# A change to a kernel

A Trainium2 kernel in Tile. Each change is traced through the code before it is run; then its result is given, and at the end why.

## The inputs

From the reference program:

~~~python
D_MODEL = 1024
BATCH = 1
SEQ = 256
DEPTH = 1
HEAD_DIM = 64
A_Q_HEADS = 8
A_KV_HEADS = 2
A_GROUP = A_Q_HEADS // A_KV_HEADS
B_HEADS = 4
B_V_DIM = 2 * HEAD_DIM
A_Q = A_Q_HEADS * HEAD_DIM
A_KV = A_KV_HEADS * HEAD_DIM
B_QK = B_HEADS * 2 * HEAD_DIM
B_V = B_HEADS * B_V_DIM
MIX_WIDTH = A_Q + B_V
IN_WIDTH = A_Q + 2 * A_KV + 2 * B_QK + B_V
D_FF = 4 * D_MODEL
GRID_W = 64
ROPE_THETA = 10000.0
REL_BUCKETS = 32
REL_MAX_DIST = 128
Q_BLOCK = 128
EPS = 1e-6
D_FF_2 = 2816
MLSTM_HEADS = 4
MLSTM_DQK = 128
MLSTM_DV = 256
MLSTM_CHUNK = 64
CONV_WIDTH = 4
FOX_HEADS = 16
FOX_DH = 64
FOX_BLOCK = 128
N_MOD = 9
MLSTM_QK = MLSTM_HEADS * MLSTM_DQK
MLSTM_V = MLSTM_HEADS * MLSTM_DV
FOX_W = FOX_HEADS * FOX_DH
MIX_SPLITS = (MLSTM_QK, MLSTM_QK, MLSTM_V, MLSTM_V, MLSTM_HEADS, MLSTM_HEADS, FOX_W, FOX_W, FOX_W, FOX_HEADS, D_MODEL, D_MODEL)
MIX_WIDTH_2 = 2 * MLSTM_QK + 2 * MLSTM_V + 2 * MLSTM_HEADS + 3 * FOX_W + FOX_HEADS + 2 * D_MODEL
def setup_inputs(seed=0):
    out = dict(first_inputs(seed))
    for name, value in second_inputs(seed + 1).items():
        if name != "x":
            out[name + "_2"] = value
    return out
def setup_inputs(seed=0):
    import zlib
    import numpy as np
    out = dict(_drawn_inputs(seed))
    spreads = {}
    factors = {'a_q_norm_g': 8.0,
     'a_k_norm_g': 8.0,
     'lambda_k1': 187.904,
     'lambda_q2': 7.536,
     'lambda_k2': 8.0,
     'b_ada_2': 6.011,
     'ffn1_norm_g_2': 8.0,
     'mix_norm_g_2': 8.0,
     'conv_w_2': 19.656,
     'conv_b_2': 200.0,
     'mlstm_norm_g_2': 55.491,
     'fox_q_norm_g_2': 8.0,
     'fox_k_norm_g_2': 8.0,
     'ffn2_norm_g_2': 8.0,
     'lambda_q1': 64.0}
    for name, (base, spread) in spreads.items():
        noise = np.random.default_rng([zlib.crc32(name.encode()), seed]).standard_normal(out[name].shape)
        drawn = base * np.exp(spread * noise) if base else spread * noise
        out[name] = __import__('jax').numpy.asarray(drawn.astype(out[name].dtype))
    for name, factor in factors.items():
        out[name] = (out[name] * factor).astype(out[name].dtype)
    return out
~~~

## The kernel

This version passes the check below. Parts that the changes do not touch are left out, as marked.

~~~python
import math
from collections import deque
from contextlib import ExitStack
import numpy as np
import concourse.bass as bass
import concourse.tile as tile
from concourse import bass_isa, mybir
from concourse._compat import with_exitstack
F32 = mybir.dt.float32
F32R = mybir.dt.float32r
BF16 = mybir.dt.bfloat16
AF = mybir.ActivationFunctionType
ALU = mybir.AluOpType
AX = mybir.AxisListType.X
PSUM = bass.MemoryType.PSUM
EPS = 1e-6
NEG = -3.0e38
P = 128
D = 1024
S = 256
FF2 = 2816
LAM0 = 0.8 - 0.6 * math.exp(0.0)
def constants():
    inv = (1.0 / (np.float32(10000.0) ** (np.arange(0, 32, 2, dtype=np.float32) / np.float32(32)))).astype(np.float32)
    pos = np.arange(S)
    ang = [(p.astype(np.float32)[:, None] * inv[None, :]).astype(np.float32) for p in (pos // 64, pos % 64)]
    cos, sin = [np.cos(a) for a in ang], [np.sin(a) for a in ang]
    rope_c = np.concatenate([cos[0], cos[0], cos[1], cos[1]], axis=1).astype(np.float32)
    rope_s = np.concatenate([-sin[0], sin[0], -sin[1], sin[1]], axis=1).astype(np.float32)
    rel = np.arange(-255, 257)
    n = np.abs(rel)
    bucket = np.where(n < 8, n, 8 + sum((n >= t).astype(int) for t in (12, 16, 23, 32, 46, 64, 91))) + 16 * (rel > 0)
    onehot = np.zeros((32, 512), np.float32)
    onehot[bucket, np.arange(512)] = 1.0
    onehot = np.concatenate([(onehot.view(np.uint32) >> 16).astype(np.uint16).view(np.float32)] * 3, axis=0)
    i = np.arange(P)
    ident = np.eye(P, dtype=np.float32)
    mask_q = np.where(i[None, :] > i[:, None], NEG, 0.0).astype(np.float32)
    sel = np.zeros((P, 32), np.float32)
    for part in range(3):
        for h in range(16):
            sel[32 * part + h, h] = 1.0
            sel[32 * part + h, 16 + h] = -1.0
    packed = np.concatenate([mask_q, np.ascontiguousarray(mask_q.T), sel], axis=1)
    rope = np.concatenate([rope_c[:P], rope_c[P:], rope_s[:P], rope_s[P:]], axis=1)
    return {"ident": ident, "packed": np.ascontiguousarray(packed), "rope": np.ascontiguousarray(rope), "onehot": onehot}
def layout(a):
    two = lambda v: np.concatenate([v, v], axis=-1).reshape(-1, P)
    rows = [two(a["b_q_norm_g"]), two(a["b_k_norm_g"])]
    rows += [np.reshape(v, (-1, P)) for v in (
        a["b_subln_g"], a["c_2"], a["conv_w_2"], a["conv_b_2"], a["b_mix_2"][:, :1024], a["fox_q_norm_g_2"], a["fox_k_norm_g_2"],
        a["attn_norm_g"], a["mlp_norm_g"])]
    gates, zero = [slice(6152, 6168), slice(3072, 3076), slice(3076, 3080)], lambda v, n: np.zeros(v.shape[:-1] + (n,), np.float32)
    apart = lambda v: np.concatenate([v[..., gates[0]], zero(v, 16), v[..., gates[1]], zero(v, 28), v[..., gates[2]]], axis=-1)
    b = apart(a["b_mix_2"])
    rows.append(np.concatenate([b, zero(b, P - N_GATE)], axis=-1))
    row = [a[n] for n in ("a_q_norm_g", "a_k_norm_g", "lambda_q1", "lambda_k1", "lambda_q2", "lambda_k2")]
    return {
        "rows": np.concatenate(rows, axis=0),
        "row": np.concatenate(row, axis=1),
        "gate_w": np.ascontiguousarray(apart(a["w_mix_2"])[0]),
    }
R_BQ, R_BK, R_SUB, R_C, R_CW, R_CB, R_MIX, R_FQ, R_FK, R_GA, R_GM, R_GB, N_ROWS = 0, 1, 2, 3, 11, 43, 51, 59, 67, 75, 83, 91, 92
O_AQ, O_LAM, N_ROW = 0, 128, 384
N_GATE = 68
C_MQ, C_MT, C_SEL, C_WIDTH = 0, 128, 256, 288
C_RC, C_RS = 0, 128
class Stream:
    RAW, HL = 7, 6
    def __init__(self, tc, pool):
        self.tc, self.nc, self.pool = tc, tc.nc, pool
        self.uses = deque()
        self.last = None
        self.items = []
        self.raw = {}
        self.out = {}
        self.n_load = self.n_split = 0
        self.live = 0
    def add(self, w, k, c0, n, use=None, eng="vector", room=None):
        self.items.append((w, k, c0, n, use, eng, room))
        return len(self.items) - 1
    def load_to(self, i):
        while self.n_load < min(i, len(self.items)):
            w, k, c0, n = self.items[self.n_load][:4]
            r = self.pool.tile([P, 2, 512], F32, tag="raw", name=f"raw{self.n_load}", bufs=self.RAW)
            if n == 1024:
                self.nc.sync.dma_start(r.rearrange("p a c -> p (a c)"), w[k * P : (k + 1) * P, c0 : c0 + n])
            else:
                self.nc.sync.dma_start(r[:, :, :n], w[k * P : (k + 2) * P, c0 : c0 + n].rearrange("(k p) c -> p k c", p=P))
            self.raw[self.n_load] = r
            self.n_load += 1
    def split_to(self, i):
        nc = self.nc
        while self.n_split < min(i, len(self.items)):
            j = self.n_split
            w, k, c0, n, use, eng, room = self.items[j]
            if use is None and room is None and self.live == self.HL:
                break
            self.load_to((self.uses[0][0] if self.uses else j) + self.RAW)
            r = self.raw.pop(j)
            if use is not None:
                self.uses.append((j, use, (r, k, c0, n)))
            else:
                if room is None:
                    hi = self.pool.tile([P, 2, 512], F32R, tag="hi", name=f"hi{j}", bufs=self.HL)
                    lo = self.pool.tile([P, 2, 512], F32R, tag="lo", name=f"lo{j}", bufs=self.HL)
                    self.live += 1
                else:
                    hi, lo = room()
                nc.scalar.activation(hi[:, :, :n], r[:, :, :n], AF.Copy)
                l = getattr(nc, eng).tensor_tensor(lo[:, :, :n], r[:, :, :n], hi[:, :, :n].bitcast(F32), ALU.subtract)
                if eng == "vector":
                    self.last = j, l.ins
                self.out[j] = (hi, lo)
            self.n_split += 1
            self.use_to(self.last[0] - 1)
        self.load_to((self.uses[0][0] if self.uses else self.n_split) + self.RAW)
    def use_to(self, i):
        while self.uses and self.uses[0][0] < i:
            with self.tc.issue_after(self.last[1]):
                _, use, piece = self.uses.popleft()
                use(*piece)
    def need(self, items):
        self.split_to(items[-1] + 1)
        assert self.n_split > items[-1]
    def done(self, items):
        for i in items:
            del self.out[i]
            if self.items[i][6] is None:
                self.live -= 1
@with_exitstack
def body(ctx: ExitStack, tc: tile.TileContext, a: dict, out: bass.AP):
    nc = tc.nc
    W = {k: v[0] for k, v in a.items() if k in _INS and k != "rel_bias"}
    const = ctx.enter_context(tc.tile_pool(name="const", bufs=1))
    wp = ctx.enter_context(tc.tile_pool(name="wp", bufs=1))
    big = ctx.enter_context(tc.tile_pool(name="big", bufs=10))
    modp = ctx.enter_context(tc.tile_pool(name="modp", bufs=4))
    scr = ctx.enter_context(tc.tile_pool(name="scr", bufs=3))
    sml = ctx.enter_context(tc.tile_pool(name="sml", bufs=4))
    dram = ctx.enter_context(tc.tile_pool(name="dram", bufs=1, space=bass.MemoryType.DRAM))
    phase = ExitStack()
    ph = phase.enter_context(tc.tile_pool(name="phase1", bufs=1))
    psum = ctx.enter_context(tc.tile_pool(name="psum", bufs=1, space=PSUM))
    count, in_phase1, flex_free, in_fox = [0, 0], [True], [True], [False]
    def bank(tag, bufs, dt=F32):
        return psum.tile([P, 512], dt, tag=tag, name=tag, bufs=bufs)
    def acc():
        count[0] += 1
        return bank("flex", 1) if not (in_phase1[0] or in_fox[0]) and count[0] % 4 == 0 else bank("acc", 3)
    def aux(dt=F32):
        count[1] += 1
        return bank("flex", 1, dt) if flex_free[0] and count[1] % 5 == 0 else bank("aux", 4, dt)
    def bigt(shape, dt=F32, name="big"):
        return big.tile(shape, dt, tag="big", name=name)
    def s512(name="s512", bufs=7, dt=F32):
        return scr.tile([P, 512], dt, tag="s512", name=name, bufs=bufs)
    def small(n, name="small"):
        return sml.tile([P, n], F32, tag=f"small{n}", name=name, bufs=6)
    def table(name):
        return tc.keep_in_program_order(nc.scalar.preload_act_table_set(name)).ins
    EXP, SILU, SIGM = "natural_log_exp_and_others", "silu_and_others", "sigmoid_and_others"
    table(EXP)
    x = const.tile([P, 2, D], F32, name="x")
    rows = s512("rows")[:, :P]
    nc.sync.dma_start(rows[:N_ROWS, :], a["rows"])
    ident = const.tile([P, P], F32, name="ident")
    nc.sync.dma_start(ident, a["ident"])
    ones = const.tile([P, P], F32, name="ones")
    nc.gpsimd.memset(ones, 1.0)
    psr = aux()
    for _ in range(7):
        nc.tensor.matmul(psr[:, :P], ones, ones, start=True, stop=True)
    for half in range(2):
        nc.sync.dma_start(x[:, 0, half * 512 : (half + 1) * 512], W["x"][0:P, half * 512 : (half + 1) * 512])
    def bcast(name):
        g = modp.tile([P, D], F32, tag="gB", name=name, bufs=1)
        nc.sync.dma_start(g, W[name].partition_broadcast(P))
        return g
    st = Stream(tc, wp)
    def chunk_items(w, k0, k1, c0, n, pool=(), rooms={}):
        return [st.add(w, k, c0, n, None, "gpsimd" if (k - k0) // 2 in pool else "vector", rooms.get(k)) for k in range(k0, k1, 2)]
    mha = const.tile([P, 16], F32, name="mha")
    nc.vector.memset(mha, -0.5)
    epsc = const.tile([P, 1], F32, name="epsc")
    nc.vector.memset(epsc, EPS)
    def rsq(out_, in_, n):
        nc.gpsimd.tensor_tensor(out_, in_, mha[:, :n], ALU.pow)
    def rsqn(out_, in_, n, eps=None):
        nc.scalar.activation(out_, in_, AF.Ln, bias=epsc if eps is None else eps)
        nc.scalar.activation(out_, out_, AF.Exp, scale=-0.5)
        q = small(8, "newton")[:, :n]
        nc.vector.scalar_tensor_tensor(q, in_, EPS if eps is None else eps, out_, ALU.add, ALU.mult)
        nc.vector.scalar_tensor_tensor(q, q, -0.5, out_, ALU.mult, ALU.mult)
        nc.vector.scalar_tensor_tensor(out_, q, 1.5, out_, ALU.add, ALU.mult)
    def block(ps, xh, xl, k0, items, t, n, first, last, done=None, c0=0):
        nk = 2 * len(items)
        for i, it in enumerate(items):
            hi, lo = st.out[it]
            for j in range(2):
                k = k0 + 2 * i + j
                h, l = xh(k, t), xl(k, t)
                f = first and i == 0 and j == 0
                z = last and 2 * i + j == nk - 1
                nc.tensor.matmul(ps[:, c0:n], h, hi[:, j, c0:n], start=f, stop=False)
                nc.tensor.matmul(ps[:, c0:n], h, lo[:, j, c0:n], start=False, stop=False)
                nc.tensor.matmul(ps[:, c0:n], l, hi[:, j, c0:n], start=False, stop=z)
        if done is None:
            done = t == 1
        if done:
            st.done(items)
    def operand(name, blocks=8):
        return [bigt([P, 4, 2, S], F32R, name) for _ in range(0, blocks, 4)]
    def views(X):
        return (lambda k, t: X[k // 4][:, k % 4, 0, t * P : (t + 1) * P]), (lambda k, t: X[k // 4][:, k % 4, 1, t * P : (t + 1) * P])
    later = deque()
    def flush(keep=0):
        while len(later) > keep:
            later.popleft()()
    def chunk(xv, items, n, evac, ahead=4, even=False):
        st.need(items)
        for t in range(2):
            ps = acc()
            if t == 0:
                st.split_to(items[-1] + 1 + ahead)
            half = (len(items) + 1) // 2
            block(ps, *xv, 0, items[:half], t, n, True, False)
            if even:
                st.split_to(items[-1] + 1 + ahead)
            yield
            block(ps, *xv, 2 * half, items[half:], t, n, False, True)
            if even:
                st.split_to(items[-1] + 1 + ahead)
            flush()
            evac(t, ps)
            yield
    def across(X, items, n, evac, ahead=4):
        st.need(items)
        for h in range(n // S):
            ps = acc()
            if h == 0:
                st.split_to(items[-1] + 1 + ahead)
            for k in range(2 * len(items)):
                hi, lo = st.out[items[k // 2]]
                xh, xl = X[k // 4][:, k % 4, 0, :], X[k // 4][:, k % 4, 1, :]
                for b in range(2):
                    c = slice((2 * h + b) * P, (2 * h + b + 1) * P)
                    stand(ps[:, b * S : (b + 1) * S], hi[:, k % 2, c], lo[:, k % 2, c], xh, xl, k == b == 0, k == 7)
                if k == 3:
                    yield
            if h == n // S - 1:
                st.done(items)
            flush()
            evac(h, ps)
            yield
    def stand(ps, h, l, xh, xl, first, last):
        nc.tensor.matmul(ps, h, xh, start=first, stop=False, skip_group_check=True)
        nc.tensor.matmul(ps, l, xh, start=False, stop=False, skip_group_check=True)
        nc.tensor.matmul(ps, h, xl, start=False, stop=last, skip_group_check=True)
    def hl(src, X, k0):
        dh, dl = [X[k0 // 4][:, k0 % 4 : k0 % 4 + 2, i, :] for i in range(2)]
        v = src.rearrange("p (b q) -> p b q", b=2)
        nc.scalar.activation(dh, v, AF.Copy)
        nc.vector.tensor_tensor(dl, v, dh.bitcast(F32), ALU.subtract)
    closing = []
    def opening(xv, i0, n0, ev0, i1, n1, ev1):
        st.need(i0)
        norm(0)
        p00 = acc()
        block(p00, *xv, 0, i0, 0, n0, True, True)
        ev0(0, p00)
        st.split_to(i1[1] + 1)
        p10 = acc()
        block(p10, *xv, 0, i1[:2], 0, n1, True, False)
        norm(1)
        p01 = acc()
        block(p01, *xv, 0, i0, 1, n0, True, True)
        if closing:
            st.need(i1)
        flush()
        ev0(1, p01)
        st.need(i1)
        block(p10, *xv, 4, i1[2:], 0, n1, False, True)
        flush()
        ev1(0, p10)
        st.split_to(i1[-1] + 3)
        p11 = acc()
        block(p11, *xv, 0, i1, 1, n1, True, True)
        flush()
        ev1(1, p11)
        while closing:
            closing.pop().close()
        st.split_to(i1[-1] + 5)
    def run(g):
        for _ in g:
            pass
    def norm(t):
        norms.pop(t, lambda: None)()
    filler = deque()
    def fill(n=1):
        for _ in range(n):
            while filler:
                try:
                    next(filler[0])
                    break
                except StopIteration:
                    filler.popleft()
    def drain():
        while filler:
            fill()
    def to_hl(src, X, k0, t, nb=4, g=None):
        ps = aux()
        for b in range(nb):
            nc.tensor.transpose(ps[:, b * P : (b + 1) * P], src[:, b * P : (b + 1) * P], ident)
        v = ps[:, : nb * P].rearrange("p (b q) -> p b q", q=P)
        dh, dl = [X[k0 // 4][:, k0 % 4 : k0 % 4 + nb, i, t * P : (t + 1) * P] for i in range(2)]
        if g is None:
            nc.scalar.activation(dh, v, AF.Copy)
            nc.vector.tensor_tensor(dl, v, dh.bitcast(F32), ALU.subtract)
        else:
            nc.scalar.activation(dh, v, AF.Identity, bias=0.0, scale=g)
            nc.vector.scalar_tensor_tensor(dl, v, g, dh.bitcast(F32), ALU.mult, ALU.subtract)
    ssq = {}
    def sumsq(t, half):
        if half == 0:
            ssq[t] = small(2, "ssq")
        junk = s512("junk")
        nc.scalar.activation(junk, x[:, t, half * 512 : (half + 1) * 512], AF.Square, scale=1.0 / 32.0, accum_out=ssq[t][:, half : half + 1])
    def var_of(t):
        v = small(1, "var")
        nc.vector.tensor_scalar(v, ssq[t][:, 0:1], ssq[t][:, 1:2], EPS, ALU.add, ALU.add)
        return v
    def rstd_of(t):
        v = var_of(t)
        r = small(1, "rstd")
        rsq(r, v, 1)
        return r
    us = {}
    def xgain(t, half, g):
        us[t, half] = s512("u")
        c = slice(half * 512, (half + 1) * 512)
        nc.vector.tensor_tensor(us[t, half], x[:, t, c], g[:, c], ALU.mult)
    def xnorm(t, sh, X):
        r = rstd_of(t)
        for half in range(2):
            nc.vector.scalar_tensor_tensor(us[t, half], us[t, half], r, sh[:, half * 512 : (half + 1) * 512], ALU.mult, ALU.add)
        def pe():
            for half in range(2):
                to_hl(us[t, half], X, 4 * half, t)
        return pe
    def gained(t, half, g, X):
        ps = aux()
        for b in range(4):
            nc.tensor.transpose(ps[:, b * P : (b + 1) * P], x[:, t, (4 * half + b) * P : (4 * half + b + 1) * P], ident)
        dh, dl = [X[half][:, :, i, t * P : (t + 1) * P] for i in range(2)]
        v = s512("xg").rearrange("p (b q) -> p b q", b=4)
        gain = cols[:, g + 4 * half : g + 4 * half + 4].unsqueeze(2).to_broadcast([P, 4, P])
        nc.vector.tensor_tensor(v, ps.rearrange("p (b q) -> p b q", b=4), gain, ALU.mult)
        nc.scalar.activation(dh, v, AF.Copy)
        nc.vector.tensor_tensor(dl, v, dh.bitcast(F32), ALU.subtract)
    def head_norm(src, nh, hd, dst, eps=None, each=None, r=None):
# ... lines 362 to 366 left out
        if r is None:
            r = small(8, "rs")
        if each is not None:
            nc.vector.tensor_tensor(m[:, :nh], m[:, :nh], each[:, :nh], ALU.add)
            rsq(r[:, :nh], m[:, :nh], nh)
        else:
            rsqn(r[:, :nh], m[:, :nh], nh, eps)
        if dst is None:
# ... lines 375 to 383 left out
    onesr = const.tile([P, P], F32R, name="onesr")
    nc.scalar.activation(onesr, ones, AF.Copy)
    def ada_items(m):
        def use(r, k, c0, n):
            if k == 0:
                mod[m] = modp.tile([P, D], F32, tag="mod", name=f"mod{m}")
# ... lines 390 to 393 left out
            if k < 7:
                return
            g = bcast(("ffn1_norm_g_2", "mix_norm_g_2", "ffn2_norm_g_2")[m // 3]) if m % 3 == 1 else None
            for o in (0, 512):
                hi, lo = s512("mhi", dt=F32R), s512("mlo", dt=F32R)
# ... lines 399 to 403 left out
                if g is None:
                    nc.scalar.activation(v[:, o : o + 512], ps, AF.Copy)
                else:
                    nc.vector.scalar_tensor_tensor(v[:, o : o + 512], ps, 1.0, g[:, o : o + 512], ALU.add, ALU.mult)
        return [(W["w_ada_2"], k, m * D, D, use) for k in range(8)]
    def add_ada(lst, n):
        for _ in range(n):
            if lst:
                st.add(*lst.pop(0))
    def spread(lst, w):
        t, n = sum(w), len(lst)
        at = iter([n * sum(w[: i + 1]) // t for i in range(len(w))])
        return lambda: add_ada(lst, next(at) - (n - len(lst)))
    ada = ada_items(0) + ada_items(1) + ada_items(2)
    cdef = {
# ... lines 419 to 422 left out
    def room_big():
        r = bigt([P, 2, 2, 512], F32R, "wbig")
        return r[:, 0], r[:, 1]
    def room_ph():
        r = ph.tile([P, 2, 2, 512], F32R, name="wph")
        return r[:, 0], r[:, 1]
    it_wo = []
    for kh, rooms in ((0, [room_big, room_big, room_ph]), (4, [])):
        it_wo.append([])
        for n in range(2):
            own = {k: rooms.pop(0) for k in (kh, kh + 2) if rooms}
            it_wo[-1].append(chunk_items(W["w_out"], kh, kh + 4, n * 512, 512, (), own))
        add_ada(ada, 1)
    def down_items(w, groups, last, nxt, n_rooms):
        its = []
        for k0, k1 in groups:
            its.append((k0, []))
            for n in range(2):
                its[-1][1].append(chunk_items(w, k0, k1, n * 512, 512))
                nxt()
        free = [room_big] * n_rooms
        fin = []
        for n in range(2):
            fin.append(chunk_items(w, *last, n * 512, 512, (), {k: free.pop() for k in range(*last, 2) if free}))
        return its, (last[0], fin)
    def ffn_items(w_i, w_o, nxt):
        its = []
        for c in range(6):
            n = 512 if c < 5 else 256
            ia = chunk_items(w_i, 0, 8, c * 512, n)
            nxt()
            ib = chunk_items(w_i, 0, 8, FF2 + c * 512, n)
            nxt()
            its.append((ia, ib, n))
        return its, down_items(w_o, ((0, 8), (8, 16)), (16, 22), nxt, 6)
# ... lines 458 to 475 left out
    for its, w in ((it_bb, "w_branch_b_2"), (it_ba, "w_branch_a_2")):
        for n in range(2):
            its.append(chunk_items(W[w], 0, 8, n * 512, 512))
            if w[-3] == "b" and n == 1:
                nxt()
    it_wo2, free = [], [room_big] * 2
# ... lines 482 to 487 left out
    rb = const.tile([32, 4], F32, name="rb")
    nc.sync.dma_start(rb, a["rel_bias"])
    norms = {}
    X = operand("X")
    xv = views(X)
    nc.tensor.transpose(psr[:, :N_ROWS], rows[:N_ROWS, :], ident[:N_ROWS, :N_ROWS])
    cols = const.tile([P, N_ROWS], F32, name="cols")
    nc.vector.tensor_copy(cols, psr[:, :N_ROWS])
    for t in range(2):
        for half in range(2):
            gained(t, half, R_GA, X)
        st.split_to(2 * t + 2)
    r1, e1 = const.tile([P, 2], F32, name="r1"), const.tile([P, 2], F32, name="e1")
    for t in range(2):
# ... lines 502 to 506 left out
    gq8 = const.tile([P, 9], F32, name="gq8")
# ... lines 508 to 510 left out
    gsub = const.tile([P, 1], F32, name="gsub")
    nc.vector.tensor_scalar(gsub, cols[:, R_SUB : R_SUB + 1], 1.0 - LAM0, None, ALU.mult)
    def col(r, i):
        return cols[:, r + i : r + i + 1]
# ... lines 515 to 519 left out
    rc = ph.tile([P, 2, 2, 64], F32, name="rc")
    rs = ph.tile([P, 2, 2, 64], F32, name="rs")
    gsw = ph.tile([P, 2, 64], F32, name="gsw")
# ... lines 523 to 525 left out
    for t in range(2):
        for w in range(2):
            f = 0.125 if w == 0 else 1.0
            for dst, o, g in ((rc, C_RC, gq), (rs, C_RS, gsw)):
                nc.vector.scalar_tensor_tensor(
                    dst[:, t, w, :], rope_t[:, o + t * 64 : o + (t + 1) * 64], f, g[:, w, :], ALU.mult, ALU.mult
                )
    nlam = const.tile([P, 1], F32, name="nlam")
    lt = ph.tile([P, 2, 64], F32, name="lt")
    ls = const.tile([P, 2], F32, name="ls")
# ... lines 536 to 540 left out
    va = ph.tile([P, 2, P], F32, name="va")
    kaT = ph.tile([P, S], F32, name="kaT")
# ... lines 543 to 557 left out
    def ev_kava(t, ps):
        nc.scalar.activation(va[:, t, :], ps[:, 128:256], AF.Identity, bias=0.0, scale=r1[:, t : t + 1])
        kn, kr = s512("kn"), s512("kr")
        head_norm(ps[:, :128], 2, 64, kn[:, :128], eps=e1[:, t : t + 1])
        rope(kn[:, :128].rearrange("p (h d) -> p h d", d=64), t, 1, 2, kr[:, :128].rearrange("p (g j d) -> p g j d", g=1, d=64))
        def pe():
            p2 = aux()
            nc.tensor.transpose(p2[:, :P], kr[:, :P], ident)
            nc.scalar.activation(kaT[:, t * P : (t + 1) * P], p2[:, :P], AF.Copy)
        later.append(pe)
    qaT = bigt([P, 4, S], F32, "qaT")
    rq = ph.tile([P, 2, 8], F32, name="rq")
# ... lines 570 to 575 left out
        head_norm(ps, 8, 64, None, eps=e1[:, t : t + 1], r=rq[:, t, :])
        def pe():
            p2 = aux()
            for b in range(4):
                nc.tensor.transpose(p2[:, b * P : (b + 1) * P], qr[:, b * P : (b + 1) * P], ident)
            nc.scalar.activation(qaT[:, :, t * P : (t + 1) * P], p2.rearrange("p (b q) -> p b q", q=P), AF.Copy)
# ... lines 582 to 586 left out
        def f(t, ps):
            kn = s512("kn")
            head_norm(ps, 8, 64, kn, eps=e1[:, t : t + 1])
            def pe():
                p2 = acc()
                for b in range(4):
                    nc.tensor.transpose(p2[:, b * P : (b + 1) * P], kn[:, b * P : (b + 1) * P], ident)
                nc.scalar.activation(
                    dst[:, :, t * P : (t + 1) * P], p2.rearrange("p (b q) -> p b q", q=P), AF.Identity, bias=0.0, scale=g
                )
            later.append(pe)
        return f
    def ev_vb(t, ps):
        nc.scalar.activation(vb[:, t, :], ps, AF.Identity, bias=0.0, scale=r1[:, t : t + 1])
    MX = operand("MX")
    mv = views(MX)
    def pipelined(units, stages):
        n, m = len(units), len(stages)
        for i in range(n + m - 1):
            for s in range(m):
                u = i - s
                if 0 <= u < n:
                    stages[s](units[u])
            fill()
    class Gqa:
        def __init__(self):
            self.pv, self.rec, self.ex, self.exT, self.sm, self.oa = {}, {}, {}, {}, {}, {}
# ... lines 614 to 638 left out
        def ratios(self, u):
            qt, jp = u
            for g, sm in enumerate(self.sm.pop(u)):
                nc.vector.reciprocal(self.rec[qt][:, 4 * g + 2 * jp : 4 * g + 2 * jp + 2], sm)
        def trans(self, u):
            self.exT[u] = []
            for e in self.ex.pop(u):
                p2 = aux()
                for b in range(4):
                    nc.tensor.transpose(p2[:, b * P : (b + 1) * P], e[:, b * P : (b + 1) * P], ident)
                eT = s512("eT")
                nc.scalar.activation(eT, p2, AF.Copy)
                self.exT[u].append(eT)
        def values(self, u):
            qt, jp = u
            if jp == 0:
                self.pv[qt] = acc()
            for g, eT in enumerate(self.exT.pop(u)):
                for i in range(2):
                    h = 4 * g + 2 * jp + i
                    for kt in range(2):
                        nc.tensor.matmul(
                            self.pv[qt][:, h * 64 : (h + 1) * 64], eT[:, (2 * i + kt) * P : (2 * i + kt + 1) * P],
                            va[:, kt, g * 64 : (g + 1) * 64], start=kt == 0, stop=kt == 1,
                        )
        def norm(self, qt):
            self.oa[qt] = s512("oa")
            nc.vector.tensor_tensor(
                self.oa[qt].rearrange("p (h d) -> p h d", d=64), self.pv[qt].rearrange("p (h d) -> p h d", d=64),
                self.rec[qt].unsqueeze(2).to_broadcast([P, 8, 64]), ALU.mult,
            )
        def out(self, qt):
            to_hl(self.oa.pop(qt), MX, 0, qt)
    class Diff:
        def __init__(self):
            self.pv, self.at, self.atT, self.rec, self.sm, self.rs, self.ob = {}, {}, {}, {}, {}, {}, {}
# ... lines 675 to 681 left out
            for i in range(2):
                h = 2 * hp + i
                for c in range(2):
                    nc.tensor.matmul(
                        pss[c][:, i * S : (i + 1) * S], qbT[c * 64 : (c + 1) * 64, h, qt * P : (qt + 1) * P],
                        kbT[c * 64 : (c + 1) * 64, h, :], start=True, stop=True,
                    )
            for c in range(2):
                s.append(s512("s"))
                nc.vector.tensor_tensor(
                    s[c].rearrange("p (h k) -> p h k", h=2), pss[c].rearrange("p (h k) -> p h k", h=2),
                    bias[:, 2 * hp : 2 * hp + 2, qt, :], ALU.add,
                )
                nc.vector.tensor_reduce(nm[:, 2 * c : 2 * c + 2], s[c].rearrange("p (h k) -> p h k", h=2), AX, ALU.max, negate=True)
                for i in range(2):
                    z = 2 * c + i
                    nc.scalar.activation(
                        s[c][:, i * S : (i + 1) * S], s[c][:, i * S : (i + 1) * S], AF.Exp, bias=nm[:, z : z + 1], accum_out=sm[:, z : z + 1]
                    )
            self.at[u], self.sm[u] = s, sm
        def ratios(self, u):
            qt, hp = u
            s, sm, rr = self.at[u], self.sm.pop(u), small(4, "rr")
            nc.vector.reciprocal(rr[:, 2:4], sm[:, 2:4])
            nc.vector.scalar_tensor_tensor(rr[:, 0:2], rr[:, 2:4], nlam, sm[:, 0:2], ALU.mult, ALU.mult)
            for i in range(2):
                v = slice(i * S, (i + 1) * S)
                nc.vector.scalar_tensor_tensor(s[0][:, v], s[1][:, v], rr[:, i : i + 1], s[0][:, v], ALU.mult, ALU.add)
            nc.vector.scalar_tensor_tensor(self.rec[qt][:, 2 * hp : 2 * hp + 2], sm[:, 0:2], EPS, sm[:, 0:2], ALU.mult, ALU.mult)
        def trans(self, u):
            att = self.at.pop(u)[0]
            p2 = aux()
            for b in range(4):
                nc.tensor.transpose(p2[:, b * P : (b + 1) * P], att[:, b * P : (b + 1) * P], ident)
            aT = s512("aT")
            nc.scalar.activation(aT, p2, AF.Copy)
            self.atT[u] = aT
        def values(self, u):
            qt, hp = u
            if hp == 0:
                self.pv[qt] = bank("flex", 1)
            aT = self.atT.pop(u)
            for i in range(2):
                h = 2 * hp + i
                for kt in range(2):
                    nc.tensor.matmul(
                        self.pv[qt][:, h * P : (h + 1) * P], aT[:, (2 * i + kt) * P : (2 * i + kt + 1) * P], vb[:, kt, h * P : (h + 1) * P],
                        start=kt == 0, stop=kt == 1,
                    )
            if hp == 1:
                self.rs[qt] = small(8, "rs")
                head_norm(self.pv[qt], 4, P, None, each=self.rec[qt], r=self.rs[qt])
        def norm(self, qt):
            self.ob[qt] = s512("ob")
            nc.vector.tensor_tensor(
                self.ob[qt].rearrange("p (h d) -> p h d", d=P), self.pv[qt].rearrange("p (h d) -> p h d", d=P),
                self.rs[qt][:, :4].unsqueeze(2).to_broadcast([P, 4, P]), ALU.mult,
            )
        def out(self, qt):
            to_hl(self.ob.pop(qt), MX, 4, qt, g=gsub)
    evs = {"kb": ev_b(kbT, gbk), "qb": ev_b(qbT, gbq), "vb": ev_vb}
    opening(xv, it_c["kava"], 256, ev_kava, it_c["qa"], 512, ev_qa)
    oh = ph.tile([96, S], F32, name="oh")
    nc.sync.dma_start(oh, a["onehot"])
    rbp, rbb, rbr = ph.tile([96, 4], BF16, name="rbp"), ph.tile([32, 4], BF16, name="rbb"), ph.tile([32, 4], F32, name="rbr")
    nc.vector.tensor_copy(rbp[0:32], rb)
    nc.vector.tensor_tensor(rbr, rb, rbp[0:32], ALU.subtract)
    nc.vector.tensor_copy(rbb, rbr)
    nc.vector.tensor_copy(rbp[32:64], rbb)
    nc.vector.tensor_tensor(rbr, rbr, rbb, ALU.subtract)
    nc.vector.tensor_copy(rbp[64:96], rbr)
    bias = bigt([P, 4, 2, S], F32, "bias")
    for h in range(4):
        psb = aux()
        nc.tensor.matmul(psb, rbp[:, h : h + 1].to_broadcast([96, P]), oh.bitcast(BF16), start=True, stop=True)
        v = bias[:, h].rearrange("p t k -> p (t k)")
        if h % 2:
            nc.vector.tensor_copy(v, psb)
        else:
            nc.scalar.activation(v, psb, AF.Copy)
    pitch = 512
    toep = dram.tile([4, P * (pitch + 1)], F32, name="toep")
    nc.sync.dma_start(toep.rearrange("h (p j) -> p h j", j=pitch + 1)[:, :, :512], bias.rearrange("p h t k -> p h (t k)"))
    tr = toep[:, : P * pitch].rearrange("h (p j) -> p h j", j=pitch)
    sc = const.tile([P, 8], F32, name="sc")
    c8 = cols[:, R_C : R_C + 8]
    nc.scalar.activation(sc, c8, AF.Exp, scale=-1.0)
    nc.vector.tensor_scalar(sc, sc, 1.0, None, ALU.add)
    nc.vector.reciprocal(sc, sc)
    nc.vector.tensor_tensor(sc, sc, c8, ALU.mult)
    for nm in ("kb", "qb", "vb"):
        filler.append(chunk(xv, it_c[nm], 512, evs[nm], even=True))
    wo_ps = {}
    def wout_q(t, kh):
        for n in range(2):
            first = (n, t) not in wo_ps
            if first:
                wo_ps[n, t] = acc()
            st.need(it_wo[kh][n])
            block(wo_ps[n, t], *mv, 4 * kh, it_wo[kh][n], t, 512, first, not first)
            st.split_to(it_wo[1][1][-1] + 1)
            flush()
            if not first:
                ev_wo(n, t, wo_ps[n, t])
            yield
    r2 = const.tile([P, 2], F32, name="r2")
    def ev_res(n, t, ps):
        c = slice(n * 512, (n + 1) * 512)
        nc.vector.tensor_tensor(x[:, t, c], ps, x[:, t, c], ALU.add)
        sumsq(t, n)
    X = operand("X")
    def ev_wo(n, t, ps):
        ev_res(n, t, ps)
        def rest():
            gained(t, n, R_GM, X)
            if n == 1:
                nc.vector.reciprocal(r2[:, t : t + 1], var_of(t))
        later.append(rest)
    order = ExitStack()
    order.enter_context(tc.manual_schedule(engines={mybir.EngineType.PE, mybir.EngineType.Activation, mybir.EngineType.DVE}))
    flex_free[0] = False
    A, B = Gqa(), Diff()
    units = [(A, 0, 0), (A, 0, 1), (A, 1, 0), (B, 0, 0), (B, 0, 1), (A, 1, 1), (B, 1, 0), (B, 1, 1)]
    fills = [(1, 1), (1, 0), (1, 0), (1, 1), (1, 1), (0, 0), (0, 1), (0, 1), (0, 2), (0, 0), (0, 0)]
    fill(4)
    for qt in range(2):
        o = 255 - P * qt
        nc.sync.dma_start(bias[:, :, qt, :], tr[:, :, o : o + S])
    n = len(units)
    for i in range(n + 3):
        fill(fills[i][0])
        ends = units[i - 3] if i >= 3 and units[i - 3][2] == 1 else None
        if ends:
            if i == n + 2:
                fill()
            ends[0].norm(ends[1])
        if i < n:
            units[i][0].scores(units[i][1:])
        if 1 <= i <= n:
            units[i - 1][0].trans(units[i - 1][1:])
        if ends:
            if i == n + 2:
                fill()
            ends[0].out(ends[1])
            filler.append(wout_q(ends[1], 0 if ends[0] is A else 1))
        fill(fills[i][1])
        if i < n:
            units[i][0].ratios(units[i][1:])
        if 2 <= i <= n + 1:
            units[i - 2][0].values(units[i - 2][1:])
    drain()
    flush()
    order.close()
    phase.close()
    in_phase1[0] = False
    xv = views(X)
    U = operand("U", 32)
    Xu = X
    def ev_up(c):
        def f(t, ps):
            r = s512("r")
            nc.scalar.activation(r, ps, AF.Relu)
            nc.scalar.activation(r, r, AF.Square)
            later.append(lambda: to_hl(r, U, 4 * c, t))
        return f
    def ev_upx(c):
        def f(h, ps):
            r = s512("r")
            nc.scalar.activation(r, ps, AF.Relu)
            nc.vector.tensor_tensor(r, r, ps, ALU.mult)
            hl(r, U, 4 * c + 2 * h)
        return f
    opening(xv, it_up[0], 512, ev_up(0), it_up[1], 512, ev_up(1))
    packed = s512("packed")[:, :C_WIDTH]
    nc.sync.dma_start(packed, a["packed"])
    gateh = const.tile([P, 8, N_GATE], F32R, name="gateh")
    gatel = const.tile([P, 8, N_GATE], F32R, name="gatel")
    for k in (0, 4):
        gater = s512("gater")[:, : 4 * N_GATE].rearrange("p (k c) -> p k c", k=4)
        nc.sync.dma_start(gater, a["gate_w"][k * P : (k + 4) * P].rearrange("(k p) c -> p k c", p=P))
        nc.scalar.activation(gateh[:, k : k + 4], gater, AF.Copy)
        nc.vector.tensor_tensor(gatel[:, k : k + 4], gater, gateh[:, k : k + 4].bitcast(F32), ALU.subtract)
    identb = const.tile([P, P], BF16, name="identb")
    maskq = const.tile([P, 2 * P], BF16, name="maskq")
    maskt = const.tile([P, P], BF16, name="maskt")
    selb = const.tile([96, 32], BF16, name="selb")
    nc.scalar.activation(identb, ident, AF.Copy)
    for i in range(2):
        nc.scalar.activation(maskq[:, i * P : (i + 1) * P], packed[:, C_MQ : C_MQ + P], AF.Copy)
    nc.scalar.activation(maskt, packed[:, C_MT : C_MT + P], AF.Copy)
    nc.scalar.activation(selb, packed[:96, C_SEL : C_SEL + 32], AF.Copy)
    for c in range(2, 8):
        run(across(Xu, it_up[c], 512, ev_upx(c)))
    def down(its, last, uv, evac, fine=False):
        pss = {}
        for g, (k0, items) in enumerate(its):
            for n in range(2):
                st.need(items[n])
                for t in range(2):
                    if g == 0:
                        pss[n, t] = acc()
                    block(pss[n, t], *uv, k0, items[n], t, 512, g == 0, fine and n == t == 1 and g == len(its) - 1)
                    if g == n == 0:
                        flush()
                    if t == 0:
                        st.split_to(items[n][-1] + 5)
        k0, items = last
        st.need(items[0] + items[1])
        for t in range(2):
            for n in range(2):
                if fine and n == t == 1:
                    evac(n, t, pss[n, t], store=False)
                    for c0 in (0, S):
                        ps = aux()
                        block(ps, *uv, k0, items[n], t, c0 + S, True, True, c0 == S, c0)
                        evac(n, t, ps, c0, c0 + S)
                    continue
                if n == t == 1:
                    norm(0)
                block(pss[n, t], *uv, k0, items[n], t, 512, False, True)
                evac(n, t, pss[n, t])
        st.split_to(items[1][-1] + 5)
    X = operand("X")
    xv = views(X)
    def ev_dn(n, t, ps):
        c = slice(n * 512, (n + 1) * 512)
        nc.vector.scalar_tensor_tensor(x[:, t, c], ps, r2[:, t : t + 1], x[:, t, c], ALU.mult, ALU.add)
        sumsq(t, n)
        xgain(t, n, mod[1])
        if n == 1:
            norms[t] = xnorm(t, mod[0], X)
    down(*it_dn, views(U), ev_dn)
    def ev_gated(m, f, last):
        def ev(n, t, ps, c0=0, c1=512, store=True):
            c = slice(n * 512 + c0, n * 512 + c1)
            d = s512("d")[:, c0:c1]
            nc.vector.scalar_tensor_tensor(d, ps[:, c0:c1], f, mod[m][:, c], ALU.mult, ALU.mult)
            nc.vector.tensor_tensor(x[:, t, c], x[:, t, c], d, ALU.add)
            if not store:
                return
            if last:
                nc.sync.dma_start(out[t * P : (t + 1) * P, c], x[:, t, c])
            else:
                sumsq(t, n)
                xgain(t, n, mod[m + 2])
                if n == 1:
                    norms[t] = xnorm(t, mod[m + 1], X)
        return ev
    def ffn(its_in, its_out, xv, m, last):
        with tc.issue_after(table(SILU)):
            ffn_(its_in, its_out, xv, m, last)
    def ffn_(its_in, its_out, xv, m, last):
        nonlocal X
        U = operand("U", 22)
        s_ = {}
        def ev_a(n):
            def f(t, ps):
                s_[t] = s512("silu")
                nc.scalar.activation(s_[t][:, :n], ps[:, :n], AF.Silu)
            return f
        def ev_b(c, n):
            def f(t, ps):
                u = s_[t]
                nc.vector.tensor_tensor(u[:, :n], u[:, :n], ps[:, :n], ALU.mult)
                later.append(lambda: to_hl(u, U, 4 * c, t, nb=n // P))
            return f
        def ev_ax(h, ps):
            s_[h] = s512("silu")
            nc.scalar.activation(s_[h], ps, AF.Silu)
        def ev_bx(c):
            def f(h, ps):
                u = s512("u")
                nc.vector.tensor_tensor(u, s_[h], ps, ALU.mult)
                hl(u, U, 4 * c + 2 * h)
            return f
# ... lines 957 to 963 left out
        if not last:
            X = operand("X")
# ... lines 966 to 968 left out
    ph = ctx.enter_context(tc.tile_pool(name="phase2", bufs=1))
    g_ml = ph.tile([P, D], F32, name="g_ml")
    nc.sync.dma_start(g_ml, W["mlstm_norm_g_2"].rearrange("h d -> (h d)").partition_broadcast(P))
    ones_s = ph.tile([N_GATE, S], F32, name="ones_s")
# ... lines 973 to 975 left out
    def biased(c0, n=512):
        b = ph.tile([P, 512], F32, tag="bb", name="bb", bufs=2)
        nc.sync.dma_start(b[:, :n], b_mix[c0 : c0 + n].partition_broadcast(P))
        return b
    vm = bigt([P, 2, 4, 257], F32, "vm")
    nc.gpsimd.memset(vm[:, :, :, 256:257], 1.0)
    def ev_vm(c):
        b = biased(1024 + c * 512)
        def f(t, ps):
            nc.vector.tensor_tensor(
                vm[:, t, 2 * c : 2 * c + 2, :S], ps.rearrange("p (h d) -> p h d", h=2), b.rearrange("p (h d) -> p h d", h=2), ALU.add
            )
        return f
# ... lines 989 to 993 left out
    nc.scalar.activation(gt[:, :S], gps[:, :S], AF.Identity, bias=cols[:N_GATE, R_GB : R_GB + 1], scale=1.0)
    nc.vector.scalar_tensor_tensor(gl[:, :S], gt[:, :S], -1.0, gt[:, :S], ALU.mult, ALU.min)
    table(EXP)
    tc.keep_in_program_order(nc.scalar.activation(gl[:, :S], gl[:, :S], AF.Exp))
    tc.keep_in_program_order(nc.scalar.activation(gl[:, :S], gl[:, :S], AF.Ln, bias=ones[:N_GATE, 0:1]))
    silu_set = table(SILU)
    nc.vector.scalar_tensor_tensor(gl[:, :S], gt[:, :S], 0.0, gl[:, :S], ALU.min, ALU.subtract)
    FA = ph.tile([P, 2, 2, 4], F32, name="FA")
    eM = FA[:, :, 1, :]
    FMP = ph.tile([96, 2, 384], BF16, name="FMP")
# ... lines 1004 to 1012 left out
    def gates_pe():
        ps = aux()
        for t in range(2):
            nc.tensor.transpose(ps[:, t * 96 : t * 96 + N_GATE], gf[:, t * P : (t + 1) * P], ident[:N_GATE, :N_GATE])
        v = ps[:, :192].rearrange("p (t g c) -> p t g c", t=2, g=3)
        nc.vector.tensor_copy(FA, v[:, :, 1:3, 0:4])
    def gate_parts():
        v = lambda w: w[0:16, :].rearrange("p (a q) -> p a q", a=2)
        src = v(gf)
        res = v(s512("r16"))
        b = ph.tile([16, 2, S], BF16, name="b16")
# ... lines 1024 to 1031 left out
    FP, AP = FMP[:, 0, :], FMP[:, 1, :]
    qkm = bigt([P, 8, S], F32, "qkm")
    def conv(blk, ps):
        z, y = s512("z"), s512("y")
        nc.gpsimd.memset(z[:, 0:3], 0.0)
        nc.scalar.activation(z[:, 3:259], ps, AF.Identity, bias=col(R_MIX, blk), scale=1.0)
        nc.vector.tensor_scalar(y[:, :S], z[:, 0:S], col(R_CW, blk), col(R_CB, blk), ALU.mult, ALU.add)
        for j in range(1, 4):
            nc.vector.scalar_tensor_tensor(y[:, :S], z[:, j : j + S], col(R_CW, 8 * j + blk), y[:, :S], ALU.mult, ALU.add)
        silus.append(nc.scalar.activation(qkm[:, blk, :], y[:, :S], AF.Silu).ins)
    def ev_qk(c):
        def f(h, ps):
            for b in range(2):
                conv(4 * c + 2 * h + b, ps[:, b * S : (b + 1) * S])
        return f
    Xm = X
    def qk_chunk(c, items):
        yield from across(Xm, items, 512, ev_qk(c))
# ... lines 1050 to 1058 left out
    run(qk_chunk(1, it_mix["km"][0]))
    st.split_to(it_mix["km"][0][-1] + 7)
    conv_order.close()
    exp_order = ExitStack()
# ... lines 1063 to 1066 left out
    def ev_plain(dst, c, c0):
        b = biased(c0 + c * 512)
        def f(t, ps):
            nc.vector.tensor_tensor(dst[:, t, c * 512 : (c + 1) * 512], ps, b, ALU.add)
        return f
# ... lines 1072 to 1074 left out
        def f(t, ps):
            z = s512("z")
            nc.vector.tensor_tensor(z, ps, b, ALU.add)
            head_norm(z, 8, 64, z)
            def pe():
                p2 = aux()
                for i in range(4):
                    nc.tensor.transpose(p2[:, i * P : (i + 1) * P], z[:, i * P : (i + 1) * P], ident)
                nc.vector.tensor_tensor(
                    dst[:, 4 * c : 4 * c + 4, t * P : (t + 1) * P], p2.rearrange("p (b q) -> p b q", q=P),
                    gain[:, 4 * c : 4 * c + 4].unsqueeze(2).to_broadcast([P, 4, P]), ALU.mult,
                )
            later.append(pe)
        return f
    def later_chunk(its, mk):
        for c in range(2):
            yield from chunk(xv, its[c], 512, mk(c))
    filler.append(later_chunk(it_mix["qf"], lambda c: ev_f(qfT, c, 3080, fqg)))
    filler.append(later_chunk(it_mix["kf"], lambda c: ev_f(kfT, c, 4104, cols[:, R_FK : R_FK + 8])))
    filler.append(later_chunk(it_mix["vf"], lambda c: ev_plain(vf, c, 5128)))
    hA = bigt([P, 2, 4, S], F32, "hA")
    den = ph.tile([P, 2, 4], F32, name="den")
    hms = ph.tile([P, 2, 4], F32, name="hms")
    def mlstm():
# ... lines 1099 to 1113 left out
        def nums(h):
            dt = sts.pop(h)
            for t in range(2):
                ps = aux()
                o = ps[:, :257]
                if t == 0:
                    nc.tensor.matmul(o, dt[:, 0:P], vm[:, 0, h, :], start=True, stop=True)
                else:
                    nc.tensor.matmul(o, dt[:, P:S], vm[:, 0, h, :], start=True, stop=False)
                    nc.tensor.matmul(o, dt[:, S : S + P], vm[:, 1, h, :], start=False, stop=True)
# ... lines 1124 to 1127 left out
        pipelined(list(range(4)), [scores, nums])
    fill()
    mlstm()
    co = ph.tile([P, 2, 4], F32, name="co")
    ct = ph.tile([P, 2, 4], F32, name="ct")
# ... lines 1133 to 1137 left out
    cr = ph.tile([P, 2, 4], F32, name="cr")
    rsqn(cr.rearrange("p t h -> p (t h)"), ct.rearrange("p t h -> p (t h)"), 8)
    nc.vector.tensor_tensor(co, co, cr, ALU.mult)
    drain()
    flush()
    om = bigt([P, 2, D], F32, "om")
    gb = bigt([P, 2, D], F32, "gb")
    ga = bigt([P, 2, D], F32, "ga")
    filler.append(later_chunk(it_mix["om"], lambda c: ev_plain(om, c, 2048)))
    filler.append(later_chunk(it_mix["gb"], lambda c: ev_plain(gb, c, 7192)))
    filler.append(later_chunk(it_mix["ga"], lambda c: ev_plain(ga, c, 6168)))
    yb = bigt([P, 2, D], F32, "yb")
    def fox():
# ... lines 1151 to 1173 left out
        def trans(h):
            e = ex.pop(h)
            p2 = aux()
            for i in range(3):
                nc.tensor.transpose(p2[:, i * P : (i + 1) * P], e[:, i * P : (i + 1) * P], ident)
            eT = s512("eT")
            nc.vector.tensor_copy(eT[:, :384], p2[:, :384])
            exT[h] = eT
# ... lines 1182 to 1202 left out
    for t in range(2):
        for half in range(2):
            to_hl(yb[:, t, half * 512 : (half + 1) * 512], ybX, 4 * half, t)
            fill()
    drain()
    flush()
    exp_order.close()
    sig_order = ExitStack()
# ... lines 1211 to 1221 left out
    def ev_bb(c):
        v = slice(c * 512, (c + 1) * 512)
        def f(t, ps):
            nc.vector.tensor_tensor(mg[:, t, v], gb[:, t, v], ps, ALU.mult)
        return f
# ... lines 1227 to 1239 left out
    def ev_ba(c):
        v = slice(c * 512, (c + 1) * 512)
        def f(t, ps):
            d = s512("d")
            nc.vector.tensor_tensor(d, ga[:, t, v], ps, ALU.mult)
            nc.vector.tensor_tensor(mg[:, t, v], mg[:, t, v], d, ALU.add)
            later.append(lambda: to_hl(mg[:, t, v], mgX, 4 * c, t))
        return f
    for c in range(2):
        run(chunk(views(yaX), it_ba[c], 512, ev_ba(c)))
    pss = {}
    X = operand("X")
# ... lines 1252 to 1257 left out
    for t in range(2):
        for n in range(2):
            ps = acc()
            if n == t == 1:
                block(ps, *views(mgX), 0, it_wo2[n][:2], t, 512, True, False)
                norm(0)
                st.split_to(it_f2i[0][0][-1] + 1)
                block(ps, *views(mgX), 4, it_wo2[n][2:], t, 512, False, True)
            else:
                block(ps, *views(mgX), 0, it_wo2[n], t, 512, True, True)
            if t == n == 0:
                flush()
            ev_wo2(n, t, ps)
            if t == 1 and n == 0:
                st.split_to(it_f2i[0][0][-1] + 1)
    xv = views(X)
    ffn(it_f2i, it_f2o, xv, 8, True)
_INS = [
# ... lines 1276 to 1281 left out
def kernel(**inputs):
# ... lines 1283 to 1288 left out
    for name, v in named:
        arrays[f"in_{name}_dram"] = v
        aps[name] = nc.dram_tensor(f"in_{name}_dram", v.shape, mybir.dt.from_np(v.dtype), kind="ExternalInput").ap()
    out = nc.dram_tensor("out_0_dram", (1, S, D), F32, kind="ExternalOutput").ap()
# ... lines 1293 to 1297 left out
~~~

## The check

Each version is built for the chip and then run in the instruction-level simulator with its race detector on. The run must end, and the outputs must be finite and agree with the reference within bounds. A version can fail by a data race, a semaphore race, a deadlock, NaN or inf, wrong values, a read of memory that it has not written, or a refusal by the build. The simulator fills memory that was never written with NaN and refuses most reads of bytes that still belong to an earlier tile. Tile gives a tile its slot at its first write; tiles of one tag take their slots in the order in which the code first writes them, while other ready work may be reordered; a deadlock over slots is found when the kernel is built.

## Change 1, to the kernel above

~~~diff
--- before.py
+++ after.py
@@ -115,6 +115,8 @@
             self.n_split += 1
             self.use_to(self.last[0] - 1)
         self.load_to((self.uses[0][0] if self.uses else self.n_split) + self.RAW)
+    def split_some(self, i, most):
+        self.split_to(min(i, self.n_split + most))
     def use_to(self, i):
         while self.uses and self.uses[0][0] < i:
             with self.tc.issue_after(self.last[1]):
@@ -214,6 +216,15 @@
     def views(X):
         return (lambda k, t: X[k // 4][:, k % 4, 0, t * P : (t + 1) * P]), (lambda k, t: X[k // 4][:, k % 4, 1, t * P : (t + 1) * P])
     later = deque()
+    post, behind = deque(), [False]
+    def defer(f):
+        if behind[0]:
+            post.append(f)
+        else:
+            f()
+    def settle():
+        while post:
+            post.popleft()()
     def flush(keep=0):
         while len(later) > keep:
             later.popleft()()
@@ -221,18 +232,18 @@
         st.need(items)
         for t in range(2):
             ps = acc()
-            if t == 0:
+            if t == 0 and not behind[0]:
                 st.split_to(items[-1] + 1 + ahead)
             half = (len(items) + 1) // 2
             block(ps, *xv, 0, items[:half], t, n, True, False)
             if even:
-                st.split_to(items[-1] + 1 + ahead)
+                defer(lambda: st.split_some(items[-1] + 1 + ahead, 2))
             yield
             block(ps, *xv, 2 * half, items[half:], t, n, False, True)
+            flush()
+            defer(lambda: evac(t, ps))
             if even:
-                st.split_to(items[-1] + 1 + ahead)
-            flush()
-            evac(t, ps)
+                defer(lambda: st.split_some(items[-1] + 1 + ahead, 2))
             yield
     def across(X, items, n, evac, ahead=4):
         st.need(items)
@@ -779,10 +790,10 @@
                 wo_ps[n, t] = acc()
             st.need(it_wo[kh][n])
             block(wo_ps[n, t], *mv, 4 * kh, it_wo[kh][n], t, 512, first, not first)
-            st.split_to(it_wo[1][1][-1] + 1)
             flush()
             if not first:
-                ev_wo(n, t, wo_ps[n, t])
+                defer(lambda: ev_wo(n, t, wo_ps[n, t]))
+            defer(lambda: st.split_some(it_wo[1][1][-1] + 1, 2))
             yield
     r2 = const.tile([P, 2], F32, name="r2")
     def ev_res(n, t, ps):
@@ -803,7 +814,10 @@
     A, B = Gqa(), Diff()
     units = [(A, 0, 0), (A, 0, 1), (A, 1, 0), (B, 0, 0), (B, 0, 1), (A, 1, 1), (B, 1, 0), (B, 1, 1)]
     fills = [(1, 1), (1, 0), (1, 0), (1, 1), (1, 1), (0, 0), (0, 1), (0, 1), (0, 2), (0, 0), (0, 0)]
-    fill(4)
+    behind[0] = True
+    for _ in range(4):
+        fill()
+        settle()
     for qt in range(2):
         o = 255 - P * qt
         nc.sync.dma_start(bias[:, :, qt, :], tr[:, :, o : o + S])
@@ -824,11 +838,14 @@
                 fill()
             ends[0].out(ends[1])
             filler.append(wout_q(ends[1], 0 if ends[0] is A else 1))
+        settle()
         fill(fills[i][1])
         if i < n:
             units[i][0].ratios(units[i][1:])
+        settle()
         if 2 <= i <= n + 1:
             units[i - 2][0].values(units[i - 2][1:])
+    behind[0] = False
     drain()
     flush()
     order.close()
~~~

### Trace

1. The hunks in order.
 - `Stream.split_some` caps a `split_to` at `most` more items. Among the tags it touches are "raw", "hi", "lo".
 - `post`, `behind`, `defer`, `settle`: a queue of closures, run at once when `behind[0]` is False.
 - `chunk`: the split after `acc()` is skipped while `behind[0]`. Evacuation and `even` splits are deferred, and `flush()` moves ahead of the split. It touches the "acc" banks and `later`.
 - `wout_q`: `ev_wo` is deferred, and the split is deferred behind it. It touches `wo_ps`, `x`, `ssq`, `later` and operand `X`.
 - The attention loop: `fill(4)` becomes four fill/settle pairs; two `settle()` calls per trip; `behind[0]` is cleared before `drain()`.

2. `split_some`. Could fewer splits starve a matmul? `chunk` and `wout_q` still call `st.need(items)`, which runs `split_to(items[-1] + 1)` and asserts. In the chunks, `st.done` runs at t = 1 inside each half's `block`, so by the next chunk's `need` all four previous items are gone and at most two lookahead pairs are live. Four items without a room fit `HL = 6`. Closed by `st.need(items)`.

3. `defer` takes closures without bound arguments: `lambda: evac(t, ps)` and `lambda: ev_wo(n, t, wo_ps[n, t])`. In Python these look up `t`, `ps`, `n` in the generator's frame when called. Question: can a generator advance past a loop variable before `settle()` runs its closure? This depends on the fills between settles, so they are counted.

4. Yields. Each `chunk` has four yields, each `wout_q` two. `filler` starts with kb, qb, vb. The prelude does fill, settle four times: kb ends, each closure run while its `t` and `ps` are current.
 - i=0, fills (1,1): qb yield 1, settle, qb yield 2, `ratios`, settle. `evac(0, ps)` runs with t = 0.
 - i=1: qb yield 3. i=2: qb yield 4, then settle with t = 1.
 - i=3, (1,1): vb yields 1 and 2, with a settle after each.
 - i=4, (1,1): vb yields 3 and 4, with a settle after each.
 The closures in `chunk` therefore always see the intended values. The suspicion closes for `chunk`.

5. Do the deferred evacuations come before their readers? `scores` of (B, 0, 0) at i=3 reads `kbT` for heads 0 and 1 over all keys, and `qbT` for qt = 0. The kb t=1 transpose closure enters `later` in the prelude and is flushed at qb yield 2, i=0. The qb t=0 one enters at i=0 and is flushed at qb yield 4, i=2. The qb t=1 one is flushed at vb yield 2, i=3, before (B, 1, 0) at i=6. `vb` for t=1 is written by the settle after `ratios` at i=4, and `values` of (B, 0, 0) runs at i=5. All in order. `ev_b` appends its `pe` visibly; `scores` of `Gqa` is left out and does not bear on this.

6. `wout_q`. Appended at i=4: (0, kh=0). Appended at i=7: (0, kh=1). At i=8: (1, 0). At i=10: (1, 1).
 - i=6, (0,1): `wout_q(0, 0)` n=0, `first` True, no `ev_wo`. `wo_ps[0, 0]` gets a bank.
 - i=7, (0,1): the same generator, n=1, `first` True.
 - i=8, (0,2): `settle()`, then `fill(2)`. The exhausted generator is popped, and `wout_q(0, 1)` advances twice. On n=0, `first` is False, so `defer(lambda: ev_wo(n, t, wo_ps[n, t]))` is queued. On n=1 a second such closure is queued. No `settle()` stands inside `fill`, so neither has run.
 The next `settle()` follows the `ratios` line, with the frame's n equal to 1. Both closures call `ev_wo(1, 0, wo_ps[1, 0])`.

7. What follows from step 6. `ev_wo(0, 0, ...)` is never called. `ev_res(1, 0, ...)` adds the product into `x[:, 0, 512:1024]` twice, and `x[:, 0, 0:512]` never receives its product. `sumsq(0, 0)` is skipped too, so `ssq[0]` is not renewed, and `sumsq(0, 1)` writes into whatever tile `ssq[0]` held before. Whether one exists depends on code left out around `r1`, `e1`. Nothing printed shows a cycle there, so a deadlock is only possible.

8. The operand. `ev_wo` appends `rest`, which calls `gained(t, n, R_GM, X)`. `gained` writes `X[half][:, :, i, t * P : (t + 1) * P]` with half = n. With n=1 twice, `X[1]` columns 0:128 are written twice and `X[0]` columns 0:128 by nobody. `X = operand("X")` just before `ev_wo` makes new tiles of tag "big", so the older `X` does not supply those bytes.

9. Who reads `X[0]` at t = 0? After the loop, `xv = views(X)` and `opening(xv, it_up[0], 512, ev_up(0), ...)` calls `block(p00, *xv, 0, i0, 0, n0, True, True)`. Its k = 0 operand is `X[0][:, 0, 0, 0:128]`. `X[0]` columns 128:256 are written through t=1, so the tile has its slot, but columns 0:128 are unwritten in it. The slots of "big" are reused, so those bytes are fresh or left over from an earlier tile.

10. The remaining trips. At i=10 two `fill()` calls advance `wout_q(1, 0)` with no settle between, but `first` is True, so only split closures are queued, and these use `it_wo[1][1][-1]`, independent of n. `settle()` runs them. `behind[0] = False` comes before `drain()`, so `wout_q(1, 1)` runs `ev_wo` at once with the right n for t = 1. The `settle()` at the end of i=8 empties `post`, and later ones do too; nothing is left queued.

11. Engine legality and PSUM: the moved calls issue the same instructions as before, and no operand form is new. `wo_ps[0, 0]` simply loses its reader; its last access is a matmul, so its slot can still be released.

12. Weighing. The late-bound `n` at `fill(2)` in trip i=8 is certain on every schedule, since it is Python trace order. Its results include a wrong residual and an unwritten quarter of the new `X`. The first matmul of `opening` meets the unwritten bytes before any output is compared. A deadlock or a build stop through the stale `ssq[0]` stays a lesser possibility. The forecast is a read of memory not written for that tile.

Verdict before the run: it reads memory that it has not written, or goes out of bounds (chance of passing: 3 in 100).

### Result

The version read memory that it had not written, or went out of bounds.

~~~text
RuntimeError: Attempt to read data for sbuf tensor X_513 (id: 128) accessed memory that's potentially conflicting with
  - qaT_238 (line 157, id: 62)
~~~

## Trying a fix

Steps 6, 8 and 9 found this fault. X_513 is likely the new `X[0]`, whose t = 0 columns nobody writes; its slot still holds qaT_238 there. Each deferred closure must keep its own `n`. The same late binding in `chunk` is harmless today, and is mended too.

~~~diff
--- before.py
+++ after.py
@@ -242,5 +242,5 @@
             block(ps, *xv, 2 * half, items[half:], t, n, False, True)
             flush()
-            defer(lambda: evac(t, ps))
+            defer(lambda t=t, ps=ps: evac(t, ps))
             if even:
                 defer(lambda: st.split_some(items[-1] + 1 + ahead, 2))
@@ -793,5 +793,5 @@
             flush()
             if not first:
-                defer(lambda: ev_wo(n, t, wo_ps[n, t]))
+                defer(lambda n=n: ev_wo(n, t, wo_ps[n, t]))
             defer(lambda: st.split_some(it_wo[1][1][-1] + 1, 2))
             yield
~~~

The settle after `ratios` at i=8 now calls `ev_wo` for n=0 and then n=1, so both halves of `x` and both `X` tiles are filled, and `ssq[0]` is made anew. `wo_ps[0, 0]` and `wo_ps[0, 1]` are read before `wout_q(1, 0)` asks for banks at i=10, so three "acc" banks suffice. Two `junk` tiles follow each other in tag "s512". A hidden slot cycle under the manual order remains the main risk. Chance of passing: 91 in 100.

The patched version passed the check.

The run confirms that binding `n` removes the unwritten read and that the patched version holds no second fault that this check finds; it was not run on a chip. The bank count above names one key wrongly: `wo_ps` is indexed by `n, t`, so the two banks read before i=10 are `wo_ps[0, 0]` and `wo_ps[1, 0]`, while `wo_ps[0, 1]` is one that `wout_q(1, 0)` asks for at i=10. The patch cures the fault and gives up nothing: deferral and capped splits stay. The hunk in `chunk` was not tested alone and is a safeguard, since `t` and `ps` are current at each settle. No other printed closure passed to `defer` needs mending.

## Why change 1 failed

By Python's rule, a lambda looks up a free variable when it is called, not when it is made. In the kernel before the change `ev_wo` ran at once, so `n` was always current; deferral removed that protection wherever the generator moves on to its next `n` before a `settle()` runs the closure.

By the code, a chip would be harmed (not run): stale operands enter `opening`, and `x[:, 0, 512:1024]` gets its product twice while `x[:, 0, 0:512]` gets none.

The trace in hindsight. Step 6 decided it, by counting the fills of trip i=8; steps 8 and 9 carried it to the unwritten quarter of `X`. Recounted, the yields, trips and columns hold.

Step 2 is false: "at most two lookahead pairs are live". The splits queued by a chunk's half-blocks, at t=0 as well as t=1, may take two items each, up to `items[-1] + 1 + ahead` with `ahead=4` and as far as `HL` allows, so up to four lookahead pairs can be live at the next chunk's `need`. Four still fit `HL = 6`, and its conclusion stands.

The result settles step 9's "fresh or left over": the bytes belonged to `qaT`. It also settles step 7's doubt, which rested on left-out lines around `r1` and `e1`: the build got past `ssq[0]` with no deadlock. By the code, the patched version has neither the doubled residual nor the skipped `sumsq(0, 0)`.

To carry over. When a change queues closures made inside a generator, check whether the generator can advance between the queueing of a closure and the drain that runs it. If it can, each variable that the closure reads and that the advance may rebind must be bound when the closure is queued, or the queue must be drained before the generator advances.
